# A change to a kernel

A Trainium2 kernel in raw Bass. Each change is traced through the code before it is run; then its result is given, and at the end why.

## The inputs

From the reference program:

~~~python
D_MODEL = 1024
BATCH = 1
SEQ = 1024
DEPTH = 1
HEAD_DIM = 64
A_HEADS = 8
A_KV = 2
A_REP = A_HEADS // A_KV
A_WINDOW = 128
A_BLOCK = 128
B_HEADS = 8
B_KV = 2
B_REP = B_HEADS // B_KV
CMP_LEN = 32
CMP_STRIDE = 16
CMP_HIDDEN = 256
SEL_BLOCK = 64
SEL_TOPN = 16
SEL_Q_CHUNK = 64
B_WINDOW = 512
B_WIN_BLOCK = 128
N_BUCKETS = 32
MAX_EXACT = 16
MAX_DIST = 128
TOTAL_HEADS = A_HEADS + B_HEADS
N_GROUPS = 4
EXPERTS_PER_GROUP = 8
N_EXPERTS = N_GROUPS * EXPERTS_PER_GROUP
TOP_K_IN_GROUP = 2
EXPERT_FF = 512
MOE_BLOCK = 128
RMS_EPS = 1e-5
NEG = -1e30
FORCE = 1e9
A_QW = A_HEADS * HEAD_DIM
A_KVW = A_KV * HEAD_DIM
B_QW = B_HEADS * HEAD_DIM
B_KVW = B_KV * HEAD_DIM
IN_SIZES = (A_QW, A_KVW, A_KVW, B_QW, B_KVW, B_KVW, B_KVW, B_KVW, B_KVW, B_KVW, 3 * B_HEADS, 2 * D_MODEL)
IN_COLS = sum(IN_SIZES)
kernel_name = "hybrid_swa_sink_nsa_hier_moe"
_drawn_inputs = setup_inputs
def setup_inputs(seed: int = 0) -> dict:
    key = jax.random.key(seed)
    keys = iter(jax.random.split(key, 24))
    nrm = lambda shape, scale: jax.random.normal(next(keys), shape, jnp.float32) * scale
    L = DEPTH
    return {
        "x": nrm((BATCH, SEQ, D_MODEL), 1.0),
        "rel_bias": nrm((N_BUCKETS, TOTAL_HEADS), 0.5),
        "norm_mix": 1.0 + nrm((L, D_MODEL), 0.1),
        "w_in": nrm((L, D_MODEL, IN_COLS), D_MODEL ** -0.5),
        "a_sinks": nrm((L, A_HEADS), 0.5),
        "cmp_pos_k": nrm((L, CMP_LEN, HEAD_DIM), 0.5),
        "cmp_w1_k": nrm((L, CMP_LEN * HEAD_DIM, CMP_HIDDEN), (CMP_LEN * HEAD_DIM) ** -0.5),
        "cmp_w2_k": nrm((L, CMP_HIDDEN, HEAD_DIM), CMP_HIDDEN ** -0.5),
        "cmp_pos_v": nrm((L, CMP_LEN, HEAD_DIM), 0.5),
        "cmp_w1_v": nrm((L, CMP_LEN * HEAD_DIM, CMP_HIDDEN), (CMP_LEN * HEAD_DIM) ** -0.5),
        "cmp_w2_v": nrm((L, CMP_HIDDEN, HEAD_DIM), CMP_HIDDEN ** -0.5),
        "w_br_a": nrm((L, A_QW, D_MODEL), A_QW ** -0.5),
        "w_br_b": nrm((L, B_QW, D_MODEL), B_QW ** -0.5),
        "w_out": nrm((L, D_MODEL, D_MODEL), D_MODEL ** -0.5),
        "norm_ffn": 1.0 + nrm((L, D_MODEL), 0.1),
        "w_group": nrm((L, D_MODEL, N_GROUPS), D_MODEL ** -0.5),
        "b_group": nrm((L, N_GROUPS), 0.01),
        "w_expert": nrm((L, D_MODEL, N_EXPERTS), D_MODEL ** -0.5),
        "b_expert": nrm((L, N_EXPERTS), 0.01),
        "w1": nrm((L, N_EXPERTS, D_MODEL, EXPERT_FF), D_MODEL ** -0.5),
        "w3": nrm((L, N_EXPERTS, D_MODEL, EXPERT_FF), D_MODEL ** -0.5),
        "w2": nrm((L, N_EXPERTS, EXPERT_FF, D_MODEL), EXPERT_FF ** -0.5),
        "norm_final": 1.0 + nrm((D_MODEL,), 0.1),
    }
def setup_inputs(seed=0):
    import zlib
    import numpy as np
    out = dict(_drawn_inputs(seed))
    spreads = {}
    factors = {'a_sinks': 6.97, 'b_group': 3.968, 'b_expert': 4.384}
    for name, (base, spread) in spreads.items():
        noise = np.random.default_rng([zlib.crc32(name.encode()), seed]).standard_normal(out[name].shape)
        drawn = base * np.exp(spread * noise) if base else spread * noise
        out[name] = __import__('jax').numpy.asarray(drawn.astype(out[name].dtype))
    for name, factor in factors.items():
        out[name] = (out[name] * factor).astype(out[name].dtype)
    return out
~~~

## The kernel

This version passes the check below. Parts that the changes do not touch are left out, as marked.

~~~python
from contextlib import ExitStack
import numpy as np
import concourse.bass as bass
from concourse import mybir
F32 = mybir.dt.float32
BF16 = mybir.dt.bfloat16
I32 = mybir.dt.int32
ALU = mybir.AluOpType
ACT = mybir.ActivationFunctionType
X = mybir.AxisListType.X
P = 128
SEQ = 1024
D = 1024
DH = 64
REP = 4
WIN_BLOCKS = 4
NB = 63
NE = 32
NG = 4
EPG = NE // NG
FF = 512
TT = SEQ // P
KT = D // P
SLOTS = 64
MAXB = NE + 2 * SEQ // SLOTS
ENTRY = 16
EPS = 1e-5
NEG = -1e30
SC = DH ** -0.5
GELU_C = 0.7978845608028654
AQ, AK, AV, BQ, BKC, BVC, BKS, BVS, BKW, BVW, BG, MG = 0, 512, 640, 768, 1280, 1408, 1536, 1664, 1792, 1920, 2048, 2072
VG_W = 3 * P + 24
RV = 384
def shape_constants():
    dist = 255 - np.arange(RV)
    n = np.maximum(dist, 0)
    large = 16 + (np.log(np.maximum(n, 1).astype(np.float32) / np.float32(16)) / np.float32(np.log(128 / 16))
                  * np.float32(16)).astype(np.int32)
    bucket = np.where(n < 16, n, np.minimum(large, 31))
    hot = np.zeros((32, RV), np.float32)
    hot[bucket, np.arange(RV)] = 8.0
    hot_b = hot.copy()
    hot_b[31, :] -= 8.0
    mask = np.zeros((8, 2, RV), np.float32)
    mask[:, 0, (dist < 0) | (dist >= 128)] = 8 * NEG
    mask[:, 1, dist < 0] = 8 * NEG
    return np.stack([hot, hot_b], 1), mask
def attention_units():
    units = []
    for i in range(TT):
        units += [(i, "A", r, list(range(max(0, i - 1), i + 1))) for r in range(REP)]
        units += [(i, "C", 0, [0])]
        both = [REP * g + r for r in range(REP) for g in range(2)]
        units += [(i, "W", h, list(range(max(0, i - WIN_BLOCKS), i + 1))) for h in both]
        units += [(i, "S", h, list(range(i + 1))) for h in both]
    return units
def build(nc, t, out):
    ctx = ExitStack()
    def sb(name, shape, dt=F32):
        return ctx.enter_context(nc.sbuf_tensor(name, shape, dt))
    def sem(name):
        return ctx.enter_context(nc.semaphore(name))
    def scratch(name, shape, dt=F32):
        return nc.dram_tensor(name, shape, dt, kind="Internal").ap()
    rvec_d = scratch("rvec_d", (16, P, RV))
    h2_d = scratch("h2_d", (SEQ, D))
    rows_d = scratch("rows_d", (MAXB * SLOTS, D))
    hn_d = scratch("hn_d", (2 * SEQ, D // 2))
    ids_d = scratch("ids_d", ((NE + 1) * SEQ, ENTRY), I32)
    gates_d = scratch("gates_d", (KT, P, 2, SEQ))
    WA = sb("WA", [P, 24576])
    BA = sb("BA", [P, 25600])
    def wa(a, b, pat=None, /, **kw):
        v = WA[:, a:b]
        return v.rearrange(pat, **kw) if pat else v
    def ba(a, b, pat=None, /, **kw):
        v = BA[:, a:b]
        return v.rearrange(pat, **kw) if pat else v
    hnT = wa(0, 8192, "p (k t) -> p k t", k=KT)
    qa = wa(8192, 12288, "p (r t) -> p r t", r=REP)
    qb = wa(12288, 16384, "p (r t) -> p r t", r=REP)
    kz = wa(16384, 19456, "p (w t) -> p w t", w=3)
    gst = wa(19456, 20480, "p (b n) -> p b n", b=2)
    zeros = wa(20480, 20992)
    gw = wa(22528, 24576, "p (b k n) -> p b k n", b=2, k=KT)
    gin = wa(0, 4096, "p (b j t) -> p b j t", b=2, j=2)
    wbr = wa(4096, 6144, "p (b k n) -> p b k n", b=2, k=KT)
    tmp = wa(6144, 8192, "p (b j n) -> p b j n", b=2, j=2)
    xt = [wa(10496 + 1024 * i, 11520 + 1024 * i) for i in range(5)] + [wa(22528, 23552), wa(23552, 24576), ba(13312, 14336)]
    xsq = ba(14336, 15360)
    bias = ba(0, 4096, "p (h k) -> p h k", h=16)
    vgw = ba(0, KT * VG_W, "p (k n) -> p k n", k=KT)
    gel = wa(21760, 22516, "p (x n) -> p x n", x=3)
    v_sb = ba(4096, 7168, "p (w t n) -> p w t n", w=3, t=TT)
    c2 = ba(7168, 11264, "p (w g t) -> p w g t", w=2, g=2)
    xblk = ba(11264, 11264 + 2016, "p (l g n) -> p l g n", l=16, g=2)
    w1c = ba(13312, 17408, "p (l h) -> p l h", l=16)
    xs = ba(17408, 19456, "p (b n) -> p b n", b=2)
    ws = ba(19456, 25600, "p (s k n) -> p s k n", s=6, k=KT)
    pT = ba(7168, 22528, "p (s g r t) -> p s g r t", s=15, g=2, r=REP)
    PB = ba(22528, 25600, "p (b n) -> p b n", b=3)
    SLOT0 = {"S": 0, "W": 8, "A": 13}
    wout = ba(0, 8192, "p (k n) -> p k n", k=KT)
    mT = ba(8192, 16384, "p (t k n) -> p t k n", t=TT, k=KT)
    h2T = ba(16384, 18432, "p (b k n) -> p b k n", b=2, k=KT)
    gff = ba(18432, 19456)
    xr = ba(19456, 21504, "p (b n) -> p b n", b=2)
    h2 = ba(21504, 23552, "p (b n) -> p b n", b=2)
    junk = ba(23552, 24576)
    ident = sb("ident", [P, P])
    tri = sb("tri", [P, P], BF16)
    ones = sb("ones", [P, P], BF16)
    winmask = sb("winmask", [P, P], BF16)
    cmpmask = sb("cmpmask", [P, TT, 64], BF16)
    gT = sb("gT", [P, KT])
    pos = sb("pos", [P, 2, 16])
    w2c = sb("w2c", [P, 2, 2, DH])
    kcz = sb("kcz", [P, P])
    vcz = sb("vcz", [P, P])
    pc = sb("pc", [P, 8, 64])
    pcT = sb("pcT", [P, REP, P])
    gates = sb("gates", [P, TT, 24])
    tab = sb("tab", [32, 16])
    sinks = sb("sinks", [P, 2, REP])
    nsink = sb("nsink", [P, 2, REP])
    eps_t = sb("eps_t", [P, 1])
    stat = sb("stat", [P, 3, TT])
    rowok = sb("rowok", [P, 1])
    mx = sb("mx", [P, 4, 8])
    ngm = sb("ngm", [P, 4, 2])
    den = sb("den", [P, 4, 8])
    esk = sb("esk", [P, 4, 2])
    rin = sb("rin", [P, 4, 8])
    slots_i = sb("slots_i", [P, 2, TT], I32)
    tokw = sb("tokw", [P, 2, TT])
    starts_i = sb("starts_i", [P, NE + 1], I32)
    ids = sb("ids", [P, 2], I32)
    PS = ctx.enter_context(nc.psum_tensor("PS", [P, 8, 512], F32))
    names = """small_in gT_in x_in0 x_in1 x_in2 x_in3 x_in4 x_in5 x_in6 x_in7 const_ready std_done xs_ready xT_ps hnT_done
        w_in0 w_in1 w_in2 w_in3 w_in4 w_in5 vg_in w1_in0 w1_in1 proj_ps proj_act proj_dve
        kz_zero bias_ps bias_vec bias_out bias_in dve_step pool_step xblk_done hid_ps gelu_act gelu_dve cmp_ps cmp_done
        s_ready front exp_done back scaled t_done evac_act evac_dve pv_done o_evac
        m_in0 m_in1 merge_ps gate_act merge_dve wout_in gff_in xr_in0 xr_in1 out_ps h2_done h2_std
        hn2_done h2T_ps h2T_done log_ps log_done zero_done routed scattered hn_st ids_in rows_due row_col row_ps row_tab ids_held slotx_done slots_done wr_in
        we0 we1 we2 we3 we4 we5 we6 we7 we8 x_blk x_tr xT_evac mm1 mm3 tanh_done hid_done hT_ps hT_done y_ps y_evac y_st
        g_in0 g_in1 fin_in0 fin_in1 fin_in2 fin_in3 fin_in4 fin_in5 fin_in6 fin_in7 g_in2 g_in3 g_in4 g_in5 g_in6 g_in7 comb_std comb_done out_st0 out_st1 act_step h2_st0 h2_st1 gate_in gw_in0 gw_in1 gst0 gst1 hu_done loop_left gelu_arg tanh_gates nsink_done comb_sum gfin_in assigned wdiag_done fin_ps wr_ready sel_done first_ps first_ids route_arg route_exp route_ps masks_ready tables y_free""".split()
    S = {n: sem(n) for n in names}
    block = ctx.enter_context(nc.Block())
    w_in = t["w_in"]
# ... lines 150 to 155 left out
    NBLK = len(blocks)
# ... lines 157 to 160 left out
    NU = len(units)
# ... lines 162 to 176 left out
    def unit_cost(u):
        return 0.9 + 0.0025 * P * len(u[3]) * (2 if u[1] == "A" else 1)
# ... lines 179 to 185 left out
    NS = len(slots)
    def slot(s):
        return slots[s] if 0 <= s < NS else []
    NGT = 4 * KT
    ZPARTS = 8
# ... lines 191 to 204 left out
    def groups_before(n, parity):
        return (n + 1 - parity) // 2
    xin = ba(8192, 8704)
    xT = ba(9216, 9728, "p (k n) -> p k n", k=KT)
    xT_out = xT.rearrange("p (h c) n -> p c h n", h=2)
# ... lines 210 to 215 left out
    fin_h = ba(12288, 20480, "p (t n) -> p t n", t=TT)
    fin_y = wa(0, 16384, "p (t k n) -> p t k n", t=TT, k=2)
    gfin = ba(20480, 21504)
    fjunk = wa(16384, 17408)
    slot_at = [(wa, 0), (wa, 12288), (ba, 12288)]
    W1 = [at(o, o + 4096, "p (k n) -> p k n", k=KT) for at, o in slot_at]
    W3 = [at(o + 4096, o + 8192, "p (k n) -> p k n", k=KT) for at, o in slot_at]
    W2 = [at(o + 8192, o + 12288, "p (k n) -> p k n", k=4) for at, o in slot_at]
    NW = len(slot_at)
# ... lines 225 to 240 left out
    pick = small[:, 304:368].rearrange("p (c n) -> p c n", c=2)
    entry = small[:, 368:496].bitcast(I32).rearrange("p (t n) -> p t n", t=TT)
    slotx_i = small[:, 496:512].bitcast(I32).rearrange("p (t c) -> p t c", c=2)
    cnt_i = ba(5312, 5344).bitcast(I32)
    nblk_i = ba(5344, 5376).bitcast(I32)
    starts_f = ba(5376, 5376 + NE + 1)
    base32 = ba(5440, 5472)
    moved = ba(5472, 5488)
    reach, far, block_row, number = ba(5504, 5536), ba(5536, 5537), ba(5537, 5538), ba(5538, 5539)
    block_row_i = BA[0:1, 5540:5540 + P].bitcast(I32)
    spread = ba(640, 1152, "p (j n) -> p j n", n=NE)
    assign = sb("assign", [P, 2 * P], BF16)
# ... lines 253 to 263 left out
    wdiag = ba(24576, 25600, "p (j c n) -> p j c n", j=TT // 2, c=2)
    def load_expert(sp, e, par, used=None, rows_first=False):
        for j, (name, dst, k) in enumerate((("w1", W1, KT), ("w3", W3, KT), ("w2", W2, 4))):
            if used is not None:
                sp.wait_ge(S[("mm1", "mm3", "y_ps")[j]], used)
            if rows_first and j == 1:
                sp.wait_ge(S["x_blk"], 16)
            order = "e (k p) n -> e p k n" if name == "w2" else "e (p k) n -> e p k n"
            src = t[name].rearrange(order, p=P)[bass.ds(e, 1)].rearrange("e p k n -> (e p) k n")
            sp.dma_start(dst[par][:, :, :], src).then_inc(S[f"we{3 * par + j}"], 16)
    def summed(i):
        return fin_h[:, i, :] if i % 2 else PS[:, i:i + 2, :].rearrange("p a n -> p (a n)")
    def store_out(sp, i):
        sp.wait_ge(S["comb_done"], i + 1)
        sp.dma_start(out.rearrange("b t n -> (b t) n")[P * i:P * i + P, :], fin_h[:, i, :]).then_inc(S[f"out_st{i % 2}"], 16)
    SMALL = [(tab[:, :], t["rel_bias"]),
# ... lines 280 to 285 left out
    NSMALL = len(SMALL)
# ... lines 287 to 303 left out
            if name in ("qa0", "qa1"):
                eng.wait_ge(S["bias_vec"], 2)
            yield copy((qa if name[1] == "a" else qb)[:, int(name[2]), tk:tk + 512], ps)
    def group_copies(n):
        u, members = groups[n]
        i, br, h, kbs = units[u]
        ps = PS[:, 4 + n % 2, :].rearrange("p (m t) -> p m t", t=P)
        if br == "C":
            return [(pcT[:, :, :], ps)]
        if br == "A":
            return [(pT[:, SLOT0["A"] + kb, :, h, :], ps[:, 2 * kb:2 * kb + 2, :]) for kb in range(len(kbs))]
        g, r, kb0 = h // REP, h % REP, members[0][1]
        s = SLOT0[br] + kb0
        return [(pT[:, s:s + len(members), g, r, :], ps[:, 0:len(members), :])]
    def slot_free(eng, n):
        i, br = units[groups[n][0]][:2]
        if i >= 1:
            eng.wait_ge(S["pv_done"], pv_order.index((i - 1, br)) + 1)
    @block.sync
    def _(sp):
        x_k = t["x"].rearrange("b (t p) n -> (b t) p n", p=P)
        def block_weights(c):
            for j in range(2):
                sp.dma_start(ws[:, c % 6, :, 64 * j:64 * j + 64],
                             w_in_k[:, :, blocks[c][1 + j]:blocks[c][1 + j] + 64]).then_inc(S[f"w_in{c % 6}"], 16)
        for i in range(TT):
            sp.dma_start(xt[i], x_k[i]).then_inc(S[f"x_in{i}"], 16)
            if i == 3:
                block_weights(0)
            if i == 5:
                block_weights(1)
        for j, a in enumerate((AV, BVS, BVW)):
            sp.dma_start(vgw[:, :, P * j:P * j + P], w_in_k[:, :, a:a + P]).then_inc(S["vg_in"], 16)
        sp.dma_start(vgw[:, :, 3 * P:VG_W], w_in_k[:, :, BG:BG + 24]).then_inc(S["vg_in"], 16)
        for c in range(2, 6):
            block_weights(c)
        sp.wait_ge(S["xs_ready"], TT)
        sp.dma_start(w1c[:, :, :], t["cmp_w1_k"].rearrange("(l p) h -> p l h", p=P)).then_inc(S["w1_in0"], 16)
        for c in range(6, NBLK):
            sp.wait_ge(S["proj_ps"], job_of[c - 6] + 1)
            if c == 8:
                sp.wait_ge(S["hid_ps"], 1)
                sp.dma_start(w1c[:, :, :], t["cmp_w1_v"].rearrange("(l p) h -> p l h", p=P)).then_inc(S["w1_in1"], 16)
            block_weights(c)
            if c == 9:
                sp.wait_ge(S["bias_vec"], 2)
                for w in range(2):
                    sp.dma_start(rvec_d[8 * w:8 * w + 8], tab_vec[:, w, :].unsqueeze(1).to_broadcast([8, P, RV])) \
                        .then_inc(S["bias_out"], 16)
            if c == 11:
                sp.wait_ge(S["bias_out"], 32)
                sp.wait_ge(S["proj_ps"], 4 + TT)
                toeplitz = bass.AP(rvec_d.tensor, rvec_d.offset + P - 1, [[RV - 1, P], [P * RV, 16], [1, 256]])
                sp.dma_start(bias[:, :, :], toeplitz).then_inc(S["bias_in"], 16)
        def gate_weights(wi):
            dt, j = wi // 2, wi % 2
            sp.dma_start(gw[:, j, :, :], w_in_k[:, :, MG + D * j + P * dt:MG + D * j + P * dt + P]) \
                .then_inc(S[f"gw_in{j}"], 16)
        sp.wait_ge(S["xs_ready"], TT)
        for wi in range(2):
            gate_weights(wi)
        sp.wait_ge(S["kz_zero"], 1)
        ids_z = ids_d.rearrange("r n -> (r n)").rearrange("(p a n) -> p a n", p=P, n=128)
        rows_z = rows_d.rearrange("r n -> (r n)").rearrange("(p a n) -> p a n", p=P, n=512)
        sp.dma_start(ids_z, zeros[:, 0:128].bitcast(I32).unsqueeze(1).to_broadcast([P, NE + 1, 128])) \
            .then_inc(S["zero_done"], 16)
        for n in range(NGT):
            dt, j, hf = n // 4, n // 2 % 2, n % 2
            sp.wait_ge(S["gate_act"], n + 1)
            sp.dma_start(gates_d[dt, :, j, 512 * hf:512 * hf + 512], gst[:, n % 2, :]).then_inc(S[f"gst{n % 2}"], 16)
            if hf == 1 and n // 2 + 2 < 2 * KT:
                gate_weights(n // 2 + 2)
            if n < ZPARTS:
                a, e = MAXB * n // ZPARTS, MAXB * (n + 1) // ZPARTS
                sp.dma_start(rows_z[:, a:e, :], zeros.unsqueeze(1).to_broadcast([P, e - a, 512])) \
                    .then_inc(S["zero_done"], 16)
        wbr_d = [t[n].rearrange("(g r d) n -> g d r n", g=2, r=REP) for n in ("w_br_a", "w_br_b")]
        for b in range(2):
            sp.wait_ge(S[f"gst{b}"], 16 * NGT // 2)
        for dt in range(KT):
            b = dt % 2
            if dt >= 2:
                sp.wait_ge(S["merge_ps"], 2 * (dt - 1))
                sp.wait_ge(S["merge_dve"], 2 * (dt - 1))
            for j in range(2):
                for g in range(2):
                    sp.dma_start(wbr[DH * g:DH * g + DH, b, 4 * j:4 * j + 4, :],
                                 wbr_d[j][g, :, :, P * dt:P * dt + P]).then_inc(S[f"m_in{b}"], 16)
            sp.dma_start(gin[:, b, :, :], gates_d[dt]).then_inc(S[f"m_in{b}"], 16)
            if dt == 2:
                sp.wait_ge(S["t_done"], len(groups))
                sp.wait_ge(S["pv_done"], len(pv_order))
                sp.dma_start(wout[:, :, :], t["w_out"].rearrange("(k p) n -> p k n", p=P)).then_inc(S["wout_in"], 16)
                sp.dma_start(gff, t["norm_ffn"].partition_broadcast(P)).then_inc(S["gff_in"], 16)
        hn_rows = hn_d.rearrange("(t h) n -> t (h n)", h=2)
        def store_normed(i):
            sp.wait_ge(S["hn2_done"], i + 1)
            sp.dma_start(hn_rows[P * i:P * i + P, :], mT[:, i, :, :].rearrange("p k n -> p (k n)")) \
                .then_inc(S["hn_st"], 16)
        sp.wait_ge(S["merge_ps"], 2 * KT)
        for i in range(TT):
            if i >= 2:
                sp.wait_ge(S["h2_done"], i - 1)
            sp.dma_start(xr[:, i % 2, :], x_k[i]).then_inc(S[f"xr_in{i % 2}"], 16)
            if i == 1:
                sp.wait_ge(S["merge_dve"], 2 * KT)
                for e in range(2):
                    load_expert(sp, e, e)
            if i >= 1:
                sp.wait_ge(S["h2_done"], i)
                sp.dma_start(h2_d[P * (i - 1):P * i, :], h2[:, (i - 1) % 2, :]).then_inc(S[f"h2_st{(i - 1) % 2}"], 16)
                store_normed(i - 1)
        sp.wait_ge(S["h2_done"], TT)
        sp.dma_start(h2_d[SEQ - P:SEQ, :], h2[:, (TT - 1) % 2, :]).then_inc(S[f"h2_st{(TT - 1) % 2}"], 16)
        store_normed(TT - 1)
        sp.wait_ge(S["log_done"], TT)
        sp.wait_ge(S["hn_st"], 16 * TT)
        for b in range(2):
            sp.wait_ge(S[f"h2_st{b}"], 16 * TT // 2)
        load_expert(sp, 2, 2, rows_first=True)
        sp.wait_ge(S["routed"], 1)
        def reload(e, par):
            used = sp.value_load(starts_i[0:1, bass.ds(e - NW + 1, 1)], min_val=1, max_val=MAXB)
            load_expert(sp, e, par, used)
        with sp.Fori(1, NE // NW) as e3:
            for par in range(NW):
                reload(e3 * NW + par, par)
        for e in range(NE - NE % NW, NE):
            reload(e, e % NW)
        sp.wait_ge(S["y_ps"], sp.value_load(starts_i[0:1, NE - 2:NE - 1], min_val=1, max_val=MAXB))
        for i in range(TT):
            sp.dma_start(fin_h[:, i, :], h2_d[P * i:P * i + P, :]).then_inc(S[f"fin_in{i}"], 16)
        sp.dma_start(gfin[:, :], t["norm_final"].partition_broadcast(P)).then_inc(S["gfin_in"], 16)
        for i in range(TT):
            store_out(sp, i)
        for b in range(2):
            sp.wait_ge(S[f"out_st{b}"], 16 * TT // 2)
    @block.tensor
    def _(pe):
        def evacuated(j):
            if j >= 4:
                pe.wait_ge(S["proj_act" if j % 2 == 0 else "proj_dve"], (j - 4) // 2 + 1)
        pe.wait_ge(S["const_ready"], 1)
        def turn_tokens(i):
            pe.wait_ge(S["xs_ready"], i + 1)
            if i >= 2:
                pe.wait_ge(S["hnT_done"], i - 1)
            for k in range(KT):
                mm = pe.transpose(PS[:, 4 + 2 * (i % 2) + k // 4, P * (k % 4):P * (k % 4) + P],
                                  xs[:, i % 2, P * k:P * k + P], ident[:, :])
            mm.then_inc(S["xT_ps"], 1)
        for i in range(4):
            turn_tokens(i)
        def hidden(w):
            pe.wait_ge(S["xblk_done"], w + 1)
            pe.wait_ge(S[f"w1_in{w}"], 16)
            for ht in range(2):
                for l in range(16):
                    mm = pe.matmul(PS[:, 6 + w, 126 * ht:126 * ht + 126], w1c[:, l, P * ht:P * ht + P],
                                   xblk[:, l, :, :], start=(l == 0), stop=(l == 15))
            mm.then_inc(S["hid_ps"], 1)
# ... lines 465 to 577 left out
        def gate_step(step):
            n, k = step // KT, step % KT
            dt, j, hf = n // 4, n // 2 % 2, n % 2
            if k == 0:
                if n >= 1:
                    pe.wait_ge(S["gate_act"], n)
                if hf == 0:
                    pe.wait_ge(S[f"gw_in{j}"], 16 * (dt + 1))
            mm = pe.matmul(PS[:, 6, :], gw[:, j, k, :], hnT[:, k, 512 * hf:512 * hf + 512],
                           start=(k == 0), stop=(k == KT - 1))
            if k == KT - 1:
                mm.then_inc(S["gate_in"], 1)
# ... lines 590 to 623 left out
        def turn_summed(i):
            pe.wait_ge(S["h2_done"], i + 1)
            if i >= 1:
                pe.wait_ge(S["h2T_done"], i)
            for k in range(KT):
                mm = pe.transpose(PS[:, 4 + k // 4, P * (k % 4):P * (k % 4) + P], h2[:, i % 2, P * k:P * k + P], ident[:, :])
            mm.then_inc(S["h2T_ps"], 1)
        def router(i):
            pe.wait_ge(S["h2T_done"], i + 1)
            if i == 0:
                pe.wait_ge(S["wr_ready"], 1)
            if i >= 1:
                pe.wait_ge(S["log_done"], i)
            for k in range(KT):
                mm = pe.matmul(PS[:, 6, 0:96], h2T[:, i % 2, k, :], wr[:, k, :], start=(k == 0), stop=(k == KT - 1))
            mm.then_inc(S["log_ps"], 1)
        pe.wait_ge(S["wout_in"], 16)
        pe.wait_ge(S["merge_dve"], 2 * KT)
        def rank(i):
            pe.wait_ge(S["assigned"], i + 1)
            if i >= 1:
                pe.wait_ge(S["slotx_done"], i)
            pe.matmul(PS[:, 7, 0:NE], tri[:, :], assign[:, NE * i:NE * i + NE], start=True, stop=True)
            pe.matmul(PS[:, 7, NE:2 * NE], ones[:, :], assign[:, NE * i:NE * i + NE], start=True, stop=True) \
                .then_inc(S["route_ps"], 1)
        def project(i, n, ks):
            for k in ks:
                mm = pe.matmul(PS[:, 2 * (i % 2) + n, :], mT[:, i, k, :], wout[:, k, 512 * n:512 * n + 512],
                               start=(k == 0), stop=(k == KT - 1))
            return mm
# ... lines 654 to 665 left out
        def first_rows(m):
            pe.wait_ge(S["sel_done"], m + 1)
            for h in range(2):
                mm = pe.matmul(PS[DH * h:DH * h + DH, 0, 0:2], sel[:, m, :], tok[:, h, m, :],
                               start=(m == 0), stop=(m == TT - 1), skip_group_check=True)
            return mm
# ... lines 672 to 679 left out
        def turn_rows():
            for c in range(4):
                mm = pe.transpose(PS[:, 7, P * c:P * c + P], xin[:, P * c:P * c + P], ident[:, :])
            mm.then_inc(S["x_tr"], 1)
        pe.sem_inc(S["x_tr"], 1)
        pe.wait_ge(S["slotx_done"], TT)
        pe.wait_ge(S["x_blk"], 16)
        turn_rows()
        pe.wait_ge(S["row_col"], 1)
        pe.transpose(PS[0:1, 6, 0:P], block_row, ident[:, :]).then_inc(S["row_ps"], 1)
        pe.wait_ge(S["routed"], 1)
        def expert(e, nth, par):
            lo = pe.value_load(starts_i[0:1, bass.ds(e, 1)], min_val=0, max_val=MAXB)
            hi = pe.value_load(starts_i[0:1, bass.ds(e + 1, 1)], min_val=1, max_val=MAXB)
            landed = pe.snap(nth * 16)
            with pe.Fori(lo, hi) as b:
# ... lines 696 to 704 left out
                halves = [pe.snap(b * 2 + 1), pe.snap(b * 2 + 2)]
                pe.wait_ge(S["x_blk"], rows_in)
                turn_rows()
                for j in range(2):
# ... lines 709 to 726 left out
        for j in range(TT // 2):
            i = 2 * j
            pe.wait_ge(S[f"fin_in{i}"], 16)
            for n in range(2):
                cols = slice(512 * n, 512 * n + 512)
                pe.matmul(PS[:, 2 * j + n, :], ident[:, :], fin_h[:, i, cols], start=True, stop=False)
            pe.wait_ge(S[f"g_in{i}"], 32)
            for c in range(2):
                for n in range(2):
                    mm = pe.matmul(PS[:, 2 * j + n, :], wdiag[:, j, c, :], fin_y[:, i, c, 512 * n:512 * n + 512],
                                   start=False, stop=(c == 1))
            mm.then_inc(S["fin_ps"], 1)
    @block.scalar
    def _(act):
# ... lines 741 to 763 left out
        def move_group(n):
            act.wait_ge(S["t_done"], n + 1)
            slot_free(act, n)
            for dst, src in group_copies(n):
                last = nc.scalar.copy(dst, src)
            last.then_inc(S["evac_act"], 1)
# ... lines 770 to 789 left out
        def gate_tiles(n):
            for m in tile_done_at.get(n, ()):
                act.wait_ge(S["gate_in"], m + 1)
                if m >= 2:
                    act.wait_ge(S[f"gst{m % 2}"], 16 * (m // 2))
                nc.scalar.activation(gst[:, m % 2, :], PS[:, 6, :], ACT.Tanh, scale=0.5).then_inc(S["gate_act"], 1)
        def move_groups(u):
            for m in range(first_group[u], first_group[u + 1]):
                if m % 2 == 0:
                    move_group(m)
        def move_output(i, br):
            act.wait_ge(S["pv_done"], pv_order.index((i, br)) + 1)
            act.wait_ge(S["s_ready"], last_of[(i, br)] + 1)
            dst = (qa if br == "A" else qb)[:, :, P * i:P * i + P]
            nc.scalar.copy(dst, PS[:, 7, :].rearrange("p (r t) -> p r t", r=REP)).then_inc(S["o_evac"], 1)
# ... lines 805 to 841 left out
        def gate_and_rows(b):
            act.wait_ge(S["mm1"], b + 1)
            nc.scalar.activation(th[:, :], PS[:, 0, 0:256], ACT.Tanh, scale=0.5).then_inc(S["tanh_done"], 1)
            act.wait_ge(S["x_tr"], b + 3)
            act.wait_ge(S["mm3"], b + 1)
            nc.scalar.copy(xT_out, xT_ps).then_inc(S["xT_evac"], 1)
        def put_rows(b):
            act.wait_ge(S["y_ps"], b + 1)
            nc.scalar.copy(ysb[:, :], PS[:, 3, :]).then_inc(S["y_evac"], 1)
            act.wait_ge(S["y_evac"], b + 1)
            for n in range(2):
                act.dma_start(rows_d[bass.ds(b * SLOTS, SLOTS), 512 * n:512 * n + 512],
                              ysb[DH * n:DH * n + DH, :]).then_inc(S["y_st"], 16)
        gate_and_rows(0)
# ... lines 856 to 873 left out
    def _(dve):
        steps = [0]
        def step(ins):
            steps[0] += 1
            ins.then_inc(S["dve_step"], 1)
            dve.wait_ge(S["dve_step"], steps[0])
        dve.wait_ge(S["gT_in"], 16)
        for i in range(TT + 1):
            if i < TT:
                dve.wait_ge(S["std_done"], i + 1)
                step(dve.reciprocal(stat[:, 2, i:i + 1], stat[:, 1, i:i + 1]))
                if i >= 2:
                    dve.wait_ge(S["xT_ps"], i - 1)
                dve.tensor_scalar(xs[:, i % 2, :], xt[i], stat[:, 2, i:i + 1], None, ALU.mult) \
                    .then_inc(S["xs_ready"], 1)
            if i >= 1:
                m = i - 1
                dve.wait_ge(S["xT_ps"], m + 1)
                src = PS[:, 4 + 2 * (m % 2):6 + 2 * (m % 2), :].rearrange("p a (k n) -> p (a k) n", n=P)
                dve.tensor_tensor(hnT[:, :, P * m:P * m + P], src, gT[:, :].unsqueeze(2).to_broadcast([P, KT, P]),
                                  ALU.mult).then_inc(S["hnT_done"], 1)
        def blocks_plus_pos(w):
            b = c2[:, w, 0, 0:1]
            src = bass.AP(b.tensor, b.offset, [list(b.ap[0]), [2, 16], [SEQ, 2], [16, NB]])
            dve.tensor_tensor(xblk[:, :, :, :], src, pos[:, w, :].unsqueeze(2).unsqueeze(3).to_broadcast([P, 16, 2, NB]),
                              ALU.add).then_inc(S["xblk_done"], 1)
        for j, (name, c, h) in enumerate(jobs):
# ... lines 901 to 909 left out
            if j == 5:
                dve.tensor_scalar(nsink[:, :, :], sinks[:, :, :], -1.0, None, ALU.mult).then_inc(S["nsink_done"], 1)
                dve.wait_ge(S["bias_ps"], 1)
                for w in range(2):
# ... lines 914 to 929 left out
            if j == 21:
                dve.wait_ge(S["cmp_ps"], 1)
                dve.wait_ge(S["kz_zero"], 1)
                dve.tensor_scalar(kcz[0:DH, 0:NB], PS[0:DH, 4, 0:NB], 0.5, None, ALU.mult)
                dve.tensor_scalar(kcz[DH:P, DH:DH + NB], PS[0:DH, 4, NB:2 * NB], 0.5, None, ALU.mult) \
                    .then_inc(S["cmp_done"], 1)
            if j == 27:
                dve.wait_ge(S["tanh_gates"], 1)
                step(dve.tensor_scalar(gates[:, :, :], gates[:, :, :], 0.5, 0.5, ALU.mult, ALU.add))
            if j == 29:
                dve.wait_ge(S["cmp_ps"], 2)
                for g in range(2):
                    last = dve.tensor_scalar(vcz[DH * g:DH * g + NB, DH * g:DH * g + DH], PS[0:NB, 5, DH * g:DH * g + DH],
                                             0.5, None, ALU.mult)
                last.then_inc(S["cmp_done"], 1)
        dve.wait_ge(S["bias_in"], 16)
        def front(n):
# ... lines 947 to 956 left out
            elif br == "C":
                s = PS[:, s0, :].rearrange("p (h k) -> p h k", h=8)
                step(dve.tensor_tensor(s, s, cmpmask[:, i, :].unsqueeze(1).to_broadcast([P, 8, 64]), ALU.add))
                step(dve.tensor_reduce(mx[:, v, :], s, X, ALU.max))
                if i >= 1:
                    dve.wait_ge(S["t_done"], first_group[last_of[(i - 1, "C")] + 1])
                dve.tensor_tensor(pc[:, :, :], s, mx[:, v, :].unsqueeze(2).to_broadcast([P, 8, 64]), ALU.subtract) \
                    .then_inc(S["front"], 1)
            else:
# ... lines 966 to 971 left out
                step(dve.tensor_reduce(mx[:, v, 0:1], s[:, 0:nk], X, ALU.max))
                dve.tensor_scalar(ngm[:, v, 0:1], mx[:, v, 0:1], -SC, None, ALU.mult).then_inc(S["front"], 1)
        def back(n):
            i, br, h, kbs = units[n]
# ... lines 976 to 980 left out
            elif br == "C":
# ... lines 982 to 986 left out
                if i == 0:
                    step(ins)
                    ins = dve.tensor_scalar(rin[:, v, :], rin[:, v, :], rowok[:, 0:1], None, ALU.mult)
                ins.then_inc(S["back"], 1)
            else:
                dve.reciprocal(rin[:, v, 0:1], den[:, v, 0:1]).then_inc(S["back"], 1)
        def take_groups(u):
            for m in range(first_group[u], first_group[u + 1]):
                if m % 2 == 1:
                    dve.wait_ge(S["t_done"], m + 1)
                    slot_free(dve, m)
                    for dst, src in group_copies(m):
                        last = dve.tensor_copy(dst, src)
                    last.then_inc(S["evac_dve"], 1)
# ... lines 1001 to 1023 left out
        def logits(m):
            dve.wait_ge(S["log_ps"], m + 1)
            dve.scalar_tensor_tensor(lgs[:, m, :], PS[:, 6, 0:36], stat[:, 2, m:m + 1], rbias[:, :], ALU.mult, ALU.add) \
                .then_inc(S["log_done"], 1)
        def first_of_max(out, src, best, b, rev):
            step(dve.tensor_reduce(best, src, X, ALU.max))
            step(dve.scalar_tensor_tensor(b, src, best, rev, ALU.is_equal, ALU.mult))
            step(dve.tensor_reduce(c1, b, X, ALU.max))
            return dve.tensor_scalar(out, b, c1, None, ALU.is_equal)
        def choose(m):
            dve.wait_ge(S["log_done"], m + 1)
# ... lines 1035 to 1037 left out
            step(dve.tensor_tensor(open32.rearrange("p (g e) -> p g e", g=NG), experts.rearrange("p (g e) -> p g e", g=NG),
                                   m4.unsqueeze(2).to_broadcast([P, NG, EPG]), ALU.add))
            step(first_of_max(onehot[:, m, 0, :], open32, top[:, 1, m:m + 1], b32, rev32))
            step(dve.scalar_tensor_tensor(rest32, onehot[:, m, 0, :], 2 * NEG, open32, ALU.mult, ALU.add))
# ... lines 1042 to 1045 left out
        def place(m):
            dve.wait_ge(S["route_ps"], m + 1)
            step(dve.tensor_tensor(row32, next_row, PS[:, 7, 0:NE], ALU.add))
            dve.tensor_scalar(sel[:, m, :], sel_no, row32[:, 0:1], hit[:, m:m + 1], ALU.is_equal, ALU.mult) \
                .then_inc(S["sel_done"], 1)
            step(dve.tensor_tensor(next_row, next_row, PS[:, 7, NE:2 * NE], ALU.add))
            step(dve.tensor_tensor(pick, onehot[:, m, :, :], row32.unsqueeze(1).to_broadcast([P, 2, NE]), ALU.mult))
            if m == TT - 1:
                dve.wait_ge(S["first_ps"], 1)
                dve.tensor_scalar(ids[:, 1:2], PS[:, 0, 0:1], PS[:, 0, 1:2], None, ALU.add).then_inc(S["first_ids"], 1)
            step(dve.tensor_reduce(slot_f[:, m, :], pick, X, ALU.add))
            dve.tensor_copy(slotx_i[:, m, :], slot_f[:, m, :]).then_inc(S["slotx_done"], 1)
# ... lines 1058 to 1084 left out
        step(dve.scalar_tensor_tensor(cnt_i, next_row, float(SLOTS - 1), first_row, ALU.add, ALU.subtract))
        step(dve.tensor_scalar(nblk_i, cnt_i, 6, None, ALU.arith_shift_right))
        step(dve.tensor_scalar(sums[0][:, 16:48], nblk_i, 1, None, ALU.max))
        step(dve.memset(starts_f[:, 0:1], 0.0))
        for k in range(5):
# ... lines 1090 to 1093 left out
        dve.sem_inc(S["routed"], 1)
        step(dve.tensor_tensor(G4[3][:, :, :], lgs[:, :, 0:NG], top[:, 0, :].unsqueeze(2).to_broadcast([P, TT, NG]), ALU.subtract))
        dve.tensor_tensor(G8[4], top[:, 2, :], top[:, 1, :], ALU.subtract).then_inc(S["route_arg"], 1)
        step(dve.scalar_tensor_tensor(reach, starts_f[:, 0:NE], -float(SLOTS), first_row, ALU.mult, ALU.add))
# ... lines 1098 to 1103 left out
        step(dve.tensor_tensor(spread, onehot.rearrange("p t c n -> p (t c) n"),
                               base32.unsqueeze(1).to_broadcast([P, 2 * TT, NE]), ALU.mult))
        step(dve.tensor_reduce(moved, spread, X, ALU.add))
        dve.tensor_tensor(slots_i[:, :, :].rearrange("p c t -> p t c"), moved.rearrange("p (t c) -> p t c", c=2), slot_f,
                          ALU.add).then_inc(S["slots_done"], 1)
        dve.wait_ge(S["route_exp"], 1)
        step(dve.tensor_reduce(G8[6], G4[4][:, :, :], X, ALU.add))
        step(dve.scalar_tensor_tensor(G8[7], G8[5], 1.0, G8[6], ALU.add, ALU.mult))
        step(dve.reciprocal(tokw[:, 0, :], G8[7]))
        step(dve.tensor_tensor(tokw[:, 1, :], tokw[:, 0, :], G8[5], ALU.mult))
        for j in range(TT // 2):
            for c in range(2):
                dve.tensor_scalar(wdiag[:, j, c, :], ident[:, :], tokw[:, c, 2 * j:2 * j + 1], None, ALU.mult) \
                    .then_inc(S["wdiag_done"], 1)
        total = dve.value_load(starts_i[0:1, NE:NE + 1], min_val=NE, max_val=MAXB)
        with dve.Fori(0, total) as b:
            dve.wait_ge(S["tanh_done"], b + 1)
            dve.scalar_tensor_tensor(hu[:, :], th[:, :], 1.0, PS[:, 0, 0:256], ALU.add, ALU.mult).then_inc(S["hu_done"], 1)
            dve.wait_ge(S["hu_done"], b + 1)
            dve.wait_ge(S["mm3"], b + 1)
            halves = [dve.snap(b * 2 + 1), dve.snap(b * 2 + 2)]
            for j in range(2):
                part = slice(P * j, P * j + P)
                dve.scalar_tensor_tensor(hv[:, part], hu[:, part], 0.5, PS[:, 1, part], ALU.mult, ALU.mult) \
                    .then_inc(S["hid_done"], 1)
            for j in range(2):
                dve.wait_ge(S["hT_ps"], halves[j])
                dve.tensor_copy(hT[:, j, :], PS[:, 2 + 2 * j, 0:P]).then_inc(S["hT_done"], 1)
        dve.wait_ge(S["gfin_in"], 16)
        def add_rows(i):
            if i % 2 == 0:
                return
            dve.wait_ge(S[f"fin_in{i}"], 16)
            dve.wait_ge(S[f"g_in{i}"], 32)
            step(dve.scalar_tensor_tensor(fin_h[:, i, :], fin_y[:, i, 0, :], tokw[:, 0, i:i + 1], fin_h[:, i, :],
                                          ALU.mult, ALU.add))
            dve.scalar_tensor_tensor(fin_h[:, i, :], fin_y[:, i, 1, :], tokw[:, 1, i:i + 1], fin_h[:, i, :],
                                     ALU.mult, ALU.add).then_inc(S["comb_sum"], 1)
        for n in range(TT + 1):
            if n < TT:
                add_rows(n)
            if n == 0:
                continue
            i = n - 1
            dve.wait_ge(S["comb_std"], i + 1)
            step(dve.reciprocal(stat[:, 2, i:i + 1], stat[:, 1, i:i + 1]))
            dve.scalar_tensor_tensor(fin_h[:, i, :], summed(i), stat[:, 2, i:i + 1], gfin[:, :],
                                     ALU.mult, ALU.mult).then_inc(S["comb_done"], 1)
    @block.gpsimd
    def _(pool):
        steps = [0]
        def step(ins):
            steps[0] += 1
            ins.then_inc(S["pool_step"], 1)
            pool.wait_ge(S["pool_step"], steps[0])
        g = nc.gpsimd
        step(g.memset(ident[:, :], 0.0))
        step(g.memset(eps_t[:, :], EPS))
        step(g.memset(ones[:, :], 1.0))
        step(g.memset(tri[:, :], 1.0))
        step(g.memset(winmask[:, :], 0.0))
        step(g.memset(rowok[:, :], 1.0))
        step(g.memset(cmpmask[:, :, :], 0.0))
        step(g.affine_select(out=ident[:, :], in_=ident[:, :], compare_op=ALU.not_equal, fill=1.0, base=0,
                             pattern=[[-1, P]], channel_multiplier=1))
        pool.sem_inc(S["const_ready"], 1)
        for dst, src in SMALL:
            pool.dma_start(dst, src, allow_slow_non_contiguous=True).then_inc(S["small_in"], 16)
        step(g.memset(kcz[:, :], 0.0))
        step(g.memset(vcz[:, :], 0.0))
        g.memset(zeros, 0.0).then_inc(S["kz_zero"], 1)
        pool.wait_ge(S["kz_zero"], 1)
        step(g.affine_select(out=tri[:, :], in_=tri[:, :], compare_op=ALU.is_gt, fill=0.0, base=0,
                        pattern=[[1, P]], channel_multiplier=-1))
        step(g.affine_select(out=winmask[:, :], in_=winmask[:, :], compare_op=ALU.is_gt, fill=8 * NEG, base=0,
                        pattern=[[1, P]], channel_multiplier=-1))
        step(g.affine_select(out=rowok[:, :], in_=rowok[:, :], compare_op=ALU.is_ge, fill=0.0, base=-31,
                        pattern=[[0, 1]], channel_multiplier=1))
        g.affine_select(out=cmpmask[:, :, :], in_=cmpmask[:, :, :], compare_op=ALU.is_ge, fill=8 * NEG, base=-31,
                        pattern=[[P, TT], [-16, 64]], channel_multiplier=1).then_inc(S["masks_ready"], 1)
        for n, (i, br, h, kbs) in enumerate(units):
            nk, v = P * len(kbs), n % 4
            pool.wait_ge(S["back"], n + 1)
            if br == "A":
                pr = PB[:, n % 3, 0:2 * nk].rearrange("p (g k) -> p g k", g=2)
                last = g.tensor_tensor(pr, pr, rin[:, v, 0:2].unsqueeze(2).to_broadcast([P, 2, nk]), ALU.mult)
            elif br == "C":
                last = g.tensor_tensor(pc[:, :, :], pc[:, :, :], rin[:, v, :].unsqueeze(2).to_broadcast([P, 8, 64]), ALU.mult)
            else:
                col = 3 * h + (1 if br == "S" else 2)
                pr = PB[:, n % 3, 0:nk]
                last = g.tensor_scalar(pr, pr, rin[:, v, 0:1], gates[:, i, col:col + 1], ALU.mult, ALU.mult)
            last.then_inc(S["scaled"], 1)
        pool.wait_ge(S["scaled"], NU)
        pool.wait_ge(S["t_done"], len(groups))
        pool.wait_ge(S["merge_ps"], 2 * KT)
        step(g.memset(wr[:, :, :], 0.0))
        pool.dma_start(gff_k, t["norm_ffn"].rearrange("(k p) -> p k", p=P),
                       allow_slow_non_contiguous=True).then_inc(S["wr_in"], 16)
        pool.dma_start(wr[:, :, 0:NG], t["w_group"].rearrange("(k p) n -> p k n", p=P)).then_inc(S["wr_in"], 16)
        pool.dma_start(wr[:, :, NG:NG + NE], t["w_expert"].rearrange("(k p) n -> p k n", p=P)).then_inc(S["wr_in"], 16)
        pool.dma_start(rbias[:, 0:NG], t["b_group"].partition_broadcast(P)).then_inc(S["wr_in"], 16)
        pool.dma_start(rbias[:, NG:NG + NE], t["b_expert"].partition_broadcast(P)).then_inc(S["wr_in"], 16)
        step(g.iota(rev4, [[-1, NG]], base=NG, channel_multiplier=0, allow_small_or_imprecise_dtypes=True))
        step(g.iota(rev32, [[-1, NE]], base=NE, channel_multiplier=0, allow_small_or_imprecise_dtypes=True))
        step(g.iota(first_row, [[SEQ, NE]], base=0, channel_multiplier=0, allow_small_or_imprecise_dtypes=True))
        step(g.iota(next_row, [[SEQ, NE]], base=0, channel_multiplier=0, allow_small_or_imprecise_dtypes=True))
        step(g.iota(sel_no, [[1, SLOTS]], base=0, channel_multiplier=0, allow_small_or_imprecise_dtypes=True))
        step(g.iota(tok_f[:, :, :, 0], [[1, 2], [0, TT]], base=0, channel_multiplier=2, allow_small_or_imprecise_dtypes=True))
        step(g.iota(tok_f[:, :, :, 1], [[0, 2], [2 * P, TT]], base=0, channel_multiplier=0,
                    allow_small_or_imprecise_dtypes=True))
        step(g.tensor_copy(tok, tok_f))
        for buf in sums:
            step(g.memset(buf[:, 0:16], 0.0))
        g.iota(entry, [[2 * P, TT], [1, ENTRY]], base=0, channel_multiplier=2).then_inc(S["tables"], 1)
        pool.wait_ge(S["tables"], 1)
        pool.wait_ge(S["wr_in"], 80)
        g.tensor_tensor(wr[:, :, 0:NG + NE], wr[:, :, 0:NG + NE], gff_k.unsqueeze(2).to_broadcast([P, KT, NG + NE]), ALU.mult) \
            .then_inc(S["wr_ready"], 1)
        def scatter_ids(i):
            pool.wait_ge(S["slotx_done"], i + 1)
            for c in range(2):
                g.indirect_dma_start(ids_d[:, :], bass.IndirectOffsetOnAxis(ap=slotx_i[:, i, c:c + 1], axis=0),
                                     entry[:, i, :], None).then_inc(S["scattered"], 16)
        pool.wait_ge(S["zero_done"], 16 * (ZPARTS + 1))
        for i in range(TT - 2):
            scatter_ids(i)
        pool.wait_ge(S["out_ps"], TT)
        g.iota(number, [[0, 1]], base=0, channel_multiplier=1, allow_small_or_imprecise_dtypes=True).then_inc(S["tables"], 1)
        scatter_ids(TT - 2)
        pool.wait_ge(S["first_ids"], 1)
        pool.wait_ge(S["hn_st"], 16 * TT)
        g.indirect_dma_start(xin[:, :], None, hn_d[:, :], bass.IndirectOffsetOnAxis(ap=ids[:, 1:2], axis=0)) \
            .then_inc(S["x_blk"], 16)
        scatter_ids(TT - 1)
        pool.wait_ge(S["scattered"], 16 * 2 * TT)
        def load_ids(row):
            for n in range(2):
                pool.dma_start(ids[SLOTS * n:SLOTS * n + SLOTS, 0:1], ids_d[bass.ds(row, SLOTS), n:n + 1],
                               allow_slow_non_contiguous=True).then_inc(S["ids_in"], 16)
        pool.wait_ge(S["row_tab"], 1)
        load_ids(pool.value_load(block_row_i[0:1, 1:2], min_val=0, max_val=NE * SEQ))
        total = pool.value_load(starts_i[0:1, NE:NE + 1], min_val=NE, max_val=MAXB)
        with pool.Fori(1, total + 1) as b:
            pool.wait_ge(S["ids_in"], pool.snap(b * 32))
            pool.wait_ge(S["x_tr"], pool.snap(b + 1))
            pool.sem_inc(S["rows_due"], 1)
            g.tensor_copy(ids[:, 1:2], ids[:, 0:1]).then_inc(S["ids_held"], 1)
            pool.wait_ge(S["ids_held"], b)
            pool.sem_inc(S["rows_due"], 1)
            g.indirect_dma_start(xin[:, :], None, hn_d[:, :], bass.IndirectOffsetOnAxis(ap=ids[:, 1:2], axis=0)) \
                .then_inc(S["x_blk"], 16)
            load_ids(pool.value_load(block_row_i[0:1, bass.ds(b + 1, 1)], min_val=0, max_val=NE * SEQ))
        pool.wait_ge(S["slots_done"], 1)
        pool.wait_ge(S["loop_left"], 1)
        for i in range(TT):
            for c in range(2):
                g.indirect_dma_start(fin_y[:, i, c, :], None, rows_d[0:MAXB * SLOTS, :],
                                     bass.IndirectOffsetOnAxis(ap=slots_i[:, c, i:i + 1], axis=0)).then_inc(S[f"g_in{i}"], 16)
    ctx.close()
INPUTS = ["x", "rel_bias", "norm_mix", "w_in", "a_sinks", "cmp_pos_k", "cmp_w1_k", "cmp_w2_k", "cmp_pos_v", "cmp_w1_v",
          "cmp_w2_v", "w_br_a", "w_br_b", "w_out", "norm_ffn", "w_group", "b_group", "w_expert", "b_expert", "w1", "w3",
          "w2", "norm_final"]
STACKED = [n for n in INPUTS if n not in ("x", "rel_bias", "norm_final")]
def kernel(**inputs):
    import concourse.bacc as bacc
    from concourse.bass_utils import run_bass_kernel_spmd
    nc = bacc.Bacc("TRN2", target_bir_lowering=False, num_devices=1)
    hot, mask = shape_constants()
    arrays = {n: np.ascontiguousarray(inputs[n]) for n in INPUTS}
    arrays.update(bucket_hot=hot, distance_mask=mask)
    t = {}
    for n, a in arrays.items():
        ap = nc.dram_tensor(n, a.shape, mybir.dt.from_np(a.dtype), kind="ExternalInput").ap()
        t[n] = ap[0] if n in STACKED else ap
    out = nc.dram_tensor("out", (1, SEQ, D), F32, kind="ExternalOutput").ap()
    build(nc, t, out)
    r = run_bass_kernel_spmd(nc, [arrays], core_ids=[0])
    return r.results[0]["out"]
~~~

## The check

Each version is built for the chip and then run in the instruction-level simulator with its race detector on. The run must end, and the outputs must be finite and agree with the reference within bounds. A version can fail by a data race, a semaphore race, a deadlock, NaN or inf, wrong values, a read of memory that it has not written, or a refusal by the build. The simulator fills memory that was never written with NaN and refuses most reads of bytes that still belong to an earlier tile.

## Change 1, to the kernel above

~~~diff
--- before.py
+++ after.py
@@ -81,7 +81,7 @@
     qb = wa(12288, 16384, "p (r t) -> p r t", r=REP)
     kz = wa(16384, 19456, "p (w t) -> p w t", w=3)
     gst = wa(19456, 20480, "p (b n) -> p b n", b=2)
-    zeros = wa(20480, 20992)
+    no_row = wa(20480, 20992).bitcast(I32)
     gw = wa(22528, 24576, "p (b k n) -> p b k n", b=2, k=KT)
     gin = wa(0, 4096, "p (b j t) -> p b j t", b=2, j=2)
     wbr = wa(4096, 6144, "p (b k n) -> p b k n", b=2, k=KT)
@@ -365,7 +365,7 @@
         sp.wait_ge(S["kz_zero"], 1)
         ids_z = ids_d.rearrange("r n -> (r n)").rearrange("(p a n) -> p a n", p=P, n=128)
         rows_z = rows_d.rearrange("r n -> (r n)").rearrange("(p a n) -> p a n", p=P, n=512)
-        sp.dma_start(ids_z, zeros[:, 0:128].bitcast(I32).unsqueeze(1).to_broadcast([P, NE + 1, 128])) \
+        sp.dma_start(ids_z, no_row[:, 0:128].unsqueeze(1).to_broadcast([P, NE + 1, 128])) \
             .then_inc(S["zero_done"], 16)
         for n in range(NGT):
             dt, j, hf = n // 4, n // 2 % 2, n % 2
@@ -375,7 +375,7 @@
                 gate_weights(n // 2 + 2)
             if n < ZPARTS:
                 a, e = MAXB * n // ZPARTS, MAXB * (n + 1) // ZPARTS
-                sp.dma_start(rows_z[:, a:e, :], zeros.unsqueeze(1).to_broadcast([P, e - a, 512])) \
+                sp.dma_start(rows_z[:, a:e, :], no_row.bitcast(F32).unsqueeze(1).to_broadcast([P, e - a, 512])) \
                     .then_inc(S["zero_done"], 16)
         wbr_d = [t[n].rearrange("(g r d) n -> g d r n", g=2, r=REP) for n in ("w_br_a", "w_br_b")]
         for b in range(2):
@@ -1171,7 +1171,7 @@
             pool.dma_start(dst, src, allow_slow_non_contiguous=True).then_inc(S["small_in"], 16)
         step(g.memset(kcz[:, :], 0.0))
         step(g.memset(vcz[:, :], 0.0))
-        g.memset(zeros, 0.0).then_inc(S["kz_zero"], 1)
+        g.memset(no_row, 2 * SEQ).then_inc(S["kz_zero"], 1)
         pool.wait_ge(S["kz_zero"], 1)
         step(g.affine_select(out=tri[:, :], in_=tri[:, :], compare_op=ALU.is_gt, fill=0.0, base=0,
                         pattern=[[1, P]], channel_multiplier=-1))
@@ -1251,8 +1251,8 @@
             g.tensor_copy(ids[:, 1:2], ids[:, 0:1]).then_inc(S["ids_held"], 1)
             pool.wait_ge(S["ids_held"], b)
             pool.sem_inc(S["rows_due"], 1)
-            g.indirect_dma_start(xin[:, :], None, hn_d[:, :], bass.IndirectOffsetOnAxis(ap=ids[:, 1:2], axis=0)) \
-                .then_inc(S["x_blk"], 16)
+            g.indirect_dma_start(xin[:, :], None, hn_d[:, :], bass.IndirectOffsetOnAxis(ap=ids[:, 1:2], axis=0),
+                                 bounds_check=2 * SEQ - 1, oob_is_err=False).then_inc(S["x_blk"], 16)
             load_ids(pool.value_load(block_row_i[0:1, bass.ds(b + 1, 1)], min_val=0, max_val=NE * SEQ))
         pool.wait_ge(S["slots_done"], 1)
         pool.wait_ge(S["loop_left"], 1)
~~~

### Trace

1. Hunks in order.
 - `zeros` (WA words 20480 to 20992) becomes `no_row`, the same 512 words as I32.
 - The DMA into `ids_z` takes `no_row[:, 0:128]` directly.
 - The eight DMAs into `rows_z` take `no_row.bitcast(F32)`.
 - The Pool memset writes `2 * SEQ` = 2048 instead of 0.0 and still increments `kz_zero`.
 - The gather inside the Pool loop gains `bounds_check=2 * SEQ - 1, oob_is_err=False`; `x_blk` still gets 16.

2. Shapes and legality. `ids_d` has 33·1024·16 = 540672 words, or 4224 per partition = 33·128, which matches `[P, NE + 1, 128]`. Bitcasting between 4-byte types keeps 512 columns, so the `rows_z` broadcast still has 512. Source and destination dtypes agree in both DMAs (I32 to I32, F32 to F32), so no cast arises on the SP queue; the Trainium skill's page on DMA reserves casting for GpSimd. The memset is Pool to SBUF with a 4-byte dtype, which involves no PSUM. No space changes.

3. Does any printed line still name `zeros`? The two DMA sources and the memset were the printed uses, and all three are renamed. Left-out lines could hold another use; none is shown, so none is assumed.

4. Who writes the source before it is read? `g.memset(no_row, 2 * SEQ).then_inc(S["kz_zero"], 1)` precedes `sp.wait_ge(S["kz_zero"], 1)` on sync, which stands before the `ids_z` DMA and every `rows_z` DMA. Count 1, one increment. The DMA sizes and queue places are unchanged, so reuse of these words by later expert weights has the same ordering as before.

5. What does `rows_d` hold now? The bit pattern of integer 2048 read as fp32 is a tiny positive subnormal, finite. Could an output contain it? The last gathers index `rows_d` by `slots_i`, built from `moved` plus `slot_f`, that is, the assigned slots of real tokens. Each block stores 64 rows per column half through `rows_d[bass.ds(b * SLOTS, SLOTS), ...]`, so every assigned row is overwritten. The initial value does not reach the output.

6. What does `ids_d` hold? Pool waits `zero_done` at 16·9 = 144 (one ids DMA, eight rows DMAs) before scattering. `entry` is 256·i + 2p + n, so columns 0 and 1 are 2·token and 2·token + 1. The largest is 256·7 + 254 + 1 = 2047, the last row of `hn_d` (2048 rows). Padding entries are 2048. With the bound 2047, every real index passes and exactly the padding is out of range. If the memset stored 2048.0's bits instead, the integer would be 1157627904, also out of range.

7. Does the index survive the copy? `g.tensor_copy(ids[:, 1:2], ids[:, 0:1])` is I32 to I32, and 2048 is far below 2^24, hence exact. `load_ids` at most starts at row 32768, leaving 1024 filled rows in `ids_d`; no unwritten id is read.

8. What is in a skipped partition of `xin`? The question is whether it may be unwritten or NaN. The first gather, before the loop, passes no `bounds_check`. Its ids come from `first_ids`: the sum of two PSUM columns made by `sel` matmuls for 128 partitions. An unselected slot gets 0 + 0, row 0; a selected one gets at most 2047. So all 128 partitions of `xin` are written with normalised rows first. A skip at b = 1 leaves block 0's row; at a middle trip it leaves the last row gathered there; both finite.

9. Do stale rows disturb real rows? `turn_rows` transposes `xin`, so each slot becomes a column of its own. A token's halves sit at partitions s and 64 + s, whose ids are either both real or both 2048, so a slot is wholly fresh or wholly stale. The expert interior is partly left out, but the output rows shown are slot-wise, and stale slots land only in padding rows of `rows_d`, which step 5 shows are not read. An expert with no tokens has one block of 64 skips; nothing gathers it.

10. Semaphores and races. `x_tr` at b + 1 still guards overwriting `xin`: trip 1 waits for 2, the seed plus the first turn. At b = total the prefetched block may skip every row. Does the DMA still complete? The increment of 16 belongs to the instruction, and the Trainium skill says SWDGE posts all 16 whatever the transfer shape; it does not speak of skipped rows. No wait was moved.

11. Weighing: no fault was found. The riskiest new access is the transpose of an `xin` partition that the bounded gather skipped; the first gather into `xin[:, :]`, which passes no `bounds_check`, closes it. Left over are how the bounded gather behaves when rows are skipped and unseen uses of the old name. The forecast is a pass.

Verdict before the run: it passes the check (chance of passing: 87 in 100).

### Result

The version passed the check. It also gave the right result on a Trainium2 chip.

## Why change 1 passed

A near version failed with a data race:

~~~text
RaceCondition: Single-core race (core 0)
WRITE(WA) without proper synchronization with prior op WRITE(WA) which is Pool instruction #24, but this WRITE is only synchronized with Pool instructions through #13.
Prior Instruction I-8117 :  PL Memset wait:S[pool_step]>=10 out=[dt.int32@WA_set+22400:[[24576, 128], [1, 128]]] mode=Const constant=2048  update:S[pool_step]++1
Current Instruction I-5433 : DVE TensorCopy wait:S[hid_ps]>=1 out=[dt.float32@WA_set+22264:[[24576, 128], [1, 252]]] in=[dt.float32@PS_set+3072:[[4096, 128], [1, 252]]]  update:S[dve_step]++1
~~~

From that version to this one:

~~~diff
--- before.py
+++ after.py
@@ -82,6 +82,5 @@
     kz = wa(16384, 19456, "p (w t) -> p w t", w=3)
     gst = wa(19456, 20480, "p (b n) -> p b n", b=2)
-    zeros = wa(20480, 20992)
-    no_row = wa(22400, 22528).bitcast(I32)
+    no_row = wa(20480, 20992).bitcast(I32)
     gw = wa(22528, 24576, "p (b k n) -> p b k n", b=2, k=KT)
     gin = wa(0, 4096, "p (b j t) -> p b j t", b=2, j=2)
@@ -367,5 +366,5 @@
         ids_z = ids_d.rearrange("r n -> (r n)").rearrange("(p a n) -> p a n", p=P, n=128)
         rows_z = rows_d.rearrange("r n -> (r n)").rearrange("(p a n) -> p a n", p=P, n=512)
-        sp.dma_start(ids_z, no_row.unsqueeze(1).to_broadcast([P, NE + 1, 128])) \
+        sp.dma_start(ids_z, no_row[:, 0:128].unsqueeze(1).to_broadcast([P, NE + 1, 128])) \
             .then_inc(S["zero_done"], 16)
         for n in range(NGT):
@@ -377,5 +376,5 @@
             if n < ZPARTS:
                 a, e = MAXB * n // ZPARTS, MAXB * (n + 1) // ZPARTS
-                sp.dma_start(rows_z[:, a:e, :], zeros.unsqueeze(1).to_broadcast([P, e - a, 512])) \
+                sp.dma_start(rows_z[:, a:e, :], no_row.bitcast(F32).unsqueeze(1).to_broadcast([P, e - a, 512])) \
                     .then_inc(S["zero_done"], 16)
         wbr_d = [t[n].rearrange("(g r d) n -> g d r n", g=2, r=REP) for n in ("w_br_a", "w_br_b")]
@@ -1173,6 +1172,5 @@
         step(g.memset(kcz[:, :], 0.0))
         step(g.memset(vcz[:, :], 0.0))
-        step(g.memset(no_row, 2 * SEQ))
-        g.memset(zeros, 0.0).then_inc(S["kz_zero"], 1)
+        g.memset(no_row, 2 * SEQ).then_inc(S["kz_zero"], 1)
         pool.wait_ge(S["kz_zero"], 1)
         step(g.affine_select(out=tri[:, :], in_=tri[:, :], compare_op=ALU.is_gt, fill=0.0, base=0,
~~~

The place most easily broken is where the fill value lives. `no_row = wa(20480, 20992).bitcast(I32)` keeps the words `zeros` had. They lie after `gst`, which ends at 20480, and before `gel`, which starts at 21760. Pool's `g.memset(no_row, 2 * SEQ).then_inc(S["kz_zero"], 1)` therefore touches none of `gel`.

The near version put `no_row` at 22400 to 22528. `gel` is `wa(21760, 22516, ...)`, three rows of 252 words, so its last row is 22264 to 22516. The two share 116 words. The message names that pair: the Pool memset of 2048 at 22400 and the DVE copy at 22264, which waits on `hid_ps` and is ordered only through Pool instruction #13, while the memset is #24. The deciding rule is the message's: two writes that share words need an ordering. The cure in this version is distance, not a wait.

The skipped rows hold because the gather before the loop passes no `bounds_check`, takes only ids up to 2047 and fills all of `xin`, and padding id 2048 exceeds the bound 2047 while real ids end at 2047.

The trace in hindsight. One clause of step 9 is too wide: an expert 0 with no tokens does not get "one block of 64 skips", since its block 0 comes from the gather before the loop, which reads row 0 for each unselected slot; the conclusion stands, because no token is assigned to that block. Steps 6, 8 and 9 decided that padding is skipped, that `xin` is finite beforehand and that stale slots stay in unread rows; the trace's numbers (4224 in step 2; 144, 2047 and 1157627904 in step 6) recount. Step 1 noted "the same 512 words" but no step compared that range with `gel`, which is what the near run tests. Step 4 closed later reuse by "the same ordering as before", without quoting the waits ahead of the expert load into 20480. Step 3 rested on left-out lines; step 9 partly so, on the expert interior. The result settles the doubts of steps 3 and 10: the old name is not missed, and the bounded gather completes in the simulator and on the chip.

To carry over. When a constant buffer is moved or merged inside a hand-carved array, compare its new word range with every view of that array, and find what orders each overlapping pair of accesses of which at least one is a write, on the same engine or another.
